# A change to a kernel

A Trainium2 kernel in raw Bass. Each change is traced through the code before it is run; then its result is given, and at the end why.

## The inputs

From the reference program:

~~~python
D_MODEL = 1024
BATCH = 1
SEQ = 256
DEPTH = 1
HEAD_DIM = 64
RWKV_HEADS = 6
RWKV_W = RWKV_HEADS * HEAD_DIM
D_DECAY_LORA = 64
D_AAA_LORA = 64
D_GATE_LORA = 128
RWKV_SPLITS = (RWKV_W, RWKV_W, RWKV_W, D_DECAY_LORA, D_AAA_LORA, D_GATE_LORA)
RWKV_COLS = sum(RWKV_SPLITS)
GN_EPS = 64e-5
NSA_Q_HEADS = 6
NSA_KV_GROUPS = 2
NSA_Q_PER_KV = NSA_Q_HEADS // NSA_KV_GROUPS
NSA_W = NSA_Q_HEADS * HEAD_DIM
NSA_KV_W = NSA_KV_GROUPS * HEAD_DIM
NSA_N_BRANCH = 3
NSA_SPLITS = (NSA_W,) + (NSA_KV_W,) * 6 + (NSA_Q_HEADS * NSA_N_BRANCH,)
NSA_COLS = sum(NSA_SPLITS)
CMP_LEN = 32
CMP_STRIDE = 16
CMP_HIDDEN = 128
SEL_LEN = 64
SEL_TOPK = 16
WINDOW = 512
Q_BLOCK = 64
FORCED_BONUS = 1e3
NEG_INF = -1e30
S5_GROUPS = 16
S5_CH = 16
S5_W = S5_GROUPS * S5_CH
S5_STATE = 64
DT_MIN = 0.001
DT_MAX = 0.1
D_MIX = RWKV_W + NSA_W + S5_W
N_IN = RWKV_COLS + NSA_COLS + S5_W
D_FF = 2816
CONV_W = 3
PLE_DIM = 256
NORM_EPS = 1e-6
DEPTH_2 = 2
N_POOL_LAYERS = DEPTH_2 // 2
ATTN_BLOCK = 128
def setup_inputs(seed=0):
    out = dict(first_inputs(seed))
    for name, value in second_inputs(seed + 1).items():
        if name != "x":
            out[name + "_2"] = value
    return out
def setup_inputs(seed=0):
    import zlib
    import numpy as np
    out = dict(_drawn_inputs(seed))
    spreads = {}
    factors = {'post_mix_norm': 3.738,
     'pre_ffn_norm': 3.498,
     'post_ffn_norm': 4.765,
     'rw_k_k': 7.73,
     'rw_k_a': 4.228,
     'rw_gn_w': 4.828,
     'rw_gn_b': 4.522,
     'cmp_pe_k': 64.0,
     'cmp_pe_v': 8.0,
     's5_lam_re': 64.0,
     's5_lam_im': 25.6,
     's5_log_dt': 26.544,
     's5_b_re': 36.896,
     's5_b_im': 35.752,
     's5_c_re': 36.808,
     's5_c_im': 36.28,
     'conv_b': 3.578,
     'ple_norm': 8.0,
     'ada_b_2': 3.27,
     'norm1_g_2': 7.089,
     'norm2_g_2': 4.892,
     'pool_scale_2': 3.654,
     'kv_norm_g_2': 8.0,
     'kv_ada_b_2': 8.0,
     'ffn_conv_b_2': 8.0}
    for name, (base, spread) in spreads.items():
        noise = np.random.default_rng([zlib.crc32(name.encode()), seed]).standard_normal(out[name].shape)
        drawn = base * np.exp(spread * noise) if base else spread * noise
        out[name] = __import__('jax').numpy.asarray(drawn.astype(out[name].dtype))
    for name, factor in factors.items():
        out[name] = (out[name] * factor).astype(out[name].dtype)
    return out
~~~

## The kernel

This version passes the check below. Parts that the changes do not touch are left out, as marked.

~~~python
import math
from contextlib import ExitStack
import concourse.bass as bass
from concourse import mybir
F32 = mybir.dt.float32
F32R = mybir.dt.float32r
ALU = mybir.AluOpType
ACT = mybir.ActivationFunctionType
AX = mybir.AxisListType
P = 128
T = 256
D = 1024
KT = D // P
FF = 2816
FT = FF // P
HD = 64
BANKS = 8
# ... lines 18 to 23 left out
GN_EPS = 64e-5
MAGIC = 12582912.0
RW_TILES = 11
# ... lines 27 to 41 left out
class Ledger:
    def __init__(self, eng, own):
        self.eng, self.own, self.count, self.open = eng, own, {}, {}
    def emit(self, ins, signal=None, value=None):
        signal = signal or self.own
        ins.then_inc(signal, 1)
        self.count[signal.name] = value or self.count.get(signal.name, 0) + 1
        self.open[signal.name] = (signal, self.count[signal.name])
    def settle(self):
        for signal, value in self.open.values():
            self.eng.wait_ge(signal, value)
        self.open = {}
def two_block_kernel(nc, a, out):
    ctx = ExitStack()
    with ctx:
        sems = {}
        def sem(name):
            if name not in sems:
                sems[name] = ctx.enter_context(nc.semaphore(name))
            return sems[name]
        def sb(name, cols, rows=P):
            return ctx.enter_context(nc.sbuf_tensor(name, [rows, cols], F32))
        def shaped(flat, *dims):
            names = "abcdef"[:len(dims)]
            return flat.rearrange(f"p ({' '.join(names)}) -> p {' '.join(names)}", **dict(zip(names, dims)))
        ident = sb("ident", P)
        ones_mean = sb("ones_mean", P)
        head_ones = sb("head_ones", P)
        head_mean = sb("head_mean", P)
# ... lines 71 to 88 left out
        drv = sb("drv", 32)
        cond = sb("cond", KT)
        mod = sb("mod", 112)
# ... lines 92 to 98 stand in the diff
                if off:
                    brief.enter_context(nc.sbuf_tensor(name + "_offset", [P, off], F32))
                flat = brief.enter_context(nc.sbuf_tensor(name, [P, math.prod(dims)], dtype))
            return shaped(flat, *dims)
        ring = place("ring", 0, F32, SLOTS, SLOT)
        ring_lo = place("ring_lo", 0, F32R, SLOTS, SLOT)
        hn = place("hn", HN, F32, KT, T)
        hn_lo = place("hn_lo", HN, F32R, KT, T)
        hn_hi = place("hn_hi", HN + KT * T, F32R, KT, T)
# ... lines 108 to 120 left out
        zs = at(0, RW_TILES, T)
# ... lines 122 to 159 left out
        W = [at(M0 + 768 * i, 3, T) for i in range(12)]
# ... lines 161 to 174 left out
        eT_lo = parts("eT_lo", 8192, KT, T)
        assert 13312 + FT * T <= HI0
        ct = at(5632, 2, 2, T)
        eT = at(8192, KT, T)
        sqb, yb, eb = eT, at(10240, KT, T), at(0, KT, T)
# ... lines 180 to 186 left out
        hn2 = at(14400, KT, T)
        hn2_lo, hn2_hi = parts("hn2_lo", 14400, KT, T), parts("hn2_hi", 16448, KT, T)
# ... lines 189 to 229 left out
        def col(name, i=0):
            return par[:, row0[name] + i:row0[name] + i + 1]
        def cols(name, n, i=0):
# ... lines 233 to 239 stand in the diff
        def kmaj(w, c0, c1, k0=0, k1=KT):
            return w.rearrange("(k p) n -> p k n", p=P)[:, k0:k1, c0:c1]
        def k256(w, i, k0=0, k1=KT):
# ... lines 243 to 291 left out
        def chunk_view(key):
# ... lines 293 to 297 left out
            return [shaped(flat, *chunk_src[key][0].shape[1:])]
        job_no = {}
        psum_ready = sem("psum_ready")
# ... lines 301 to 308 stand in the diff
            while k < n:
                m = min(n - k, P - (r + k) % P)
                pieces.append((r + k, m, src[k:k + m, :]))
# ... lines 312 to 327 left out
            return KEEP[3] if i == 9 else TM[i]
        @block.tensor
# ... lines 330 to 339 stand in the diff
                if key not in chunk_no:
                    slot = len(chunk_no) % SLOTS
# ... lines 342 to 348 left out
                        pe.wait_ge(sem("lo_ready"), split_no[key] + 1)
# ... lines 350 to 353 left out
                if key in split or key in early:
                    k, n = KT if key in early else chunk_src[key][0].shape[1], 0
                    n = chunk_flat(key)[0].shape[1] // k
                    return [shaped(part, k, n) for part in chunk_flat(key)[1:]]
                return chunk_view(key)
            def copied(job):
# ... lines 360 to 367 stand in the diff
                    n, m = src.shape[0], src.shape[1]
                    last = nc.tensor.transpose(b[0:m, off:off + n], src, ident[0:n, 0:n])
# ... lines 370 to 400 left out
            def first_tiles(rnd, jobs, x, ks=tuple(range(KT))):
                low, high = x
                todo = []
# ... lines 404 to 413 stand in the diff
                    for n, k in enumerate(ks):
                        if t == 0:
                            pe.wait_ge(sem("x_split"), KT * (rnd + 1) + n + 1)
                        last = mm(b, w_hi[:, k, :], low[:, k, :], start=False, stop=(n == KT - 1))
# ... lines 418 to 431 stand in the diff
                    split_tile(*tiles[7], x)
                    return
                b = opened(tiles[7][0])
# ... lines 435 to 447 stand in the diff
            ada_open = []
            def ada_columns():
# ... lines 450 to 476 left out
            mean_square(0, hn)
# ... lines 478 to 483 stand in the diff
            pe.wait_ge(sem("later_in"), later_total)
# ... lines 485 to 757 left out
                copied(("ol", s))
# ... lines 759 to 768 stand in the diff
                copied(("glu", i))
# ... lines 770 to 773 left out
            def ffn(f, first, ms):
# ... lines 775 to 778 left out
                for m in range(4):
                    outs = [opened(("down", f, 2 * m + i)) for i in range(2)]
                    if m == 3:
                        current_job = current[0]
                        b_ms = opened(("ms", ms[0]))
# ... lines 784 to 790 stand in the diff
                        for i in range(2):
# ... lines 792 to 799 left out
                        if c < 2:
                            last.then_inc(sem("down_used"), 1)
# ... lines 802 to 815 stand in the diff
                w = chunk(("pgrp", 0))[0]
# ... lines 817 to 823 left out
            def projections(c):
# ... lines 825 to 838 left out
                if c == 0:
                    pe.wait_ge(sem("x_split"), KT * 9)
# ... lines 841 to 900 left out
            projection(8, "dw", "do", (hn_lo, hn_hi), (8, hn2))
            ffn(2, 9, (9, hn))
            for s in range(2):
# ... lines 904 to 916 stand in the diff
                eng.dma_start(stage[r % P:r % P + m, r // P, :], src).then_inc(signal, 16)
# ... lines 918 to 932 left out
        def _(sp):
# ... lines 934 to 953 left out
        def _(pool):
# ... lines 955 to 1048 left out
            def low_parts(keys):
                for key in keys:
                    raw, low, high = chunk_flat(key)
                    pool.wait_ge(sem("hi_ready"), split_no[key] + 1)
                    led.emit(g.tensor_tensor(low, raw, high.bitcast(F32), ALU.subtract), sem("lo_ready"))
# ... lines 1054 to 1066 left out
        def _(dve):
            led = Ledger(dve, sem("dve_own"))
            v = nc.vector
            take0 = taker(dve)
# ... lines 1071 to 1077 left out
            def take(job):
                modulation_before(job)
                return take0(job)
            def placed(job):
                modulation_before(job)
                dve.wait_ge(*freed(job))
            def tt(o, x, y, op, signal=None, value=None):
                led.emit(v.tensor_tensor(o, x, y, op), signal, value)
            def ts(o, x, s1, op0, s2=None, op1=ALU.bypass, signal=None, value=None):
                led.emit(v.tensor_scalar(o, x, s1, s2, op0, op1) if s2 is not None else
                         v.tensor_scalar(o, x, s1, None, op0), signal, value)
            def stt(o, x, s, y, op0, op1, signal=None, value=None):
                led.emit(v.scalar_tensor_tensor(out=o, in0=x, scalar=s, in1=y, op0=op0, op1=op1), signal, value)
            def copy(o, x, signal=None, value=None):
                led.emit(v.tensor_copy(o, x), signal, value)
            def rec(o, x, signal=None):
                led.emit(v.reciprocal(o, x), signal)
            settle = led.settle
            MUL, ADD, SUB = ALU.mult, ALU.add, ALU.subtract
            def low_part(n, low, x, high):
                dve.wait_ge(sem("x_high"), KT + n + 1)
# ... lines 1099 to 1108 stand in the diff
            def early_low(c):
                raw, low, high = chunk_flat(early[c])
# ... lines 1111 to 1124 stand in the diff
            ts(drv[:, 11:14], cols("w0", 3), 0.5, MUL)
            ts(drv[:, 14:17], cols("a0", 3), 0.5, MUL)
            ts(drv[:, 17:20], cols("k_a", 3), -1.0, MUL, 1.0, ADD, signal=sem("derived"))
            dve.wait_ge(sem("later_in"), later_total)
            copy(shaped(dt_wide[0:8, :], 2, HD), dt_rows[0:8, :].unsqueeze(2).broadcast_to([8, 2, HD]), sem("dt_spread"))
# ... lines 1130 to 1136 left out
            ts(cond_wide[:, :, :], cond[:, :].unsqueeze(2).broadcast_to([P, KT, 32]), 0.5, MUL, signal=sem("cond_ready"))
# ... lines 1138 to 1438 left out
            for s in range(2):
                placed(("ol", s))
# ... lines 1441 to 1468 stand in the diff
                def product(j):
                    u = j % 2
# ... lines 1471 to 1474 left out
                def act_low(j):
                    tt(act_lo[:, j, :], act[:, j, :], act_hi[:, j, :].bitcast(F32), SUB, sem("act_split"))
# ... lines 1477 to 1498 left out
                act_low(FT - 1)
                if f:
# ... lines 1501 to 1519 stand in the diff
                stt(gsc[:, 8 * n:8 * n + 8], mod[:, c0:c0 + 8], 1.0, gn, ADD, MUL, sem("gains"))
# ... lines 1521 to 1528 left out
            for br in (1, 2):
                m = bdist[:, br, :, :]
                ts(m, m.bitcast(mybir.dt.int32), 1.0, ALU.min, FAR, MUL)
# ... lines 1532 to 1552 stand in the diff
                src = pu[:, 2 * gq:2 * gq + 2, :]
                for l in range(gq + 1):
                    sh, o = 2 ** l, pw[:, l % 2]
# ... lines 1556 to 1559 left out
                tt(src, src, inv_count[:, gq, :].unsqueeze(1).broadcast_to([P, 2, T]), MUL)
                settle()
                for i in range(2):
# ... lines 1563 to 1581 stand in the diff
                nk = P * (s + 1)
                if i >= 2:
                    dve.wait_ge(psum_ready, job_no["dp", i - 2, s] + 1)
# ... lines 1585 to 1594 left out
            def dil_out(i):
                hh, s, u = i // 2, i % 2, i % 2
                if s:
                    b = take(("dp", i, 1))
                    if i >= 2:
                        dve.wait_ge(psum_ready, job_no["dy", i - 2] + 1)
# ... lines 1601 to 1605 left out
                ts(dotok[:, s, HD * hh:HD * hh + HD], b[:, 0:HD], dst[:, i % 4, 2:3], MUL,
                   signal=freed(("dy", i))[0], value=freed(("dy", i))[1])
            dil_bias(0)
            for i in range(32):
                if i < 31:
# ... lines 1611 to 1629 stand in the diff
        @block.scalar
        def _(act_):
            led = Ledger(act_, sem("act_own"))
            take0 = taker(act_)
            sum_jobs = sorted((n, job) for job, n in job_no.items() if job[0] == "ada")
            settle = led.settle
            def af(o, x, func=ACT.Identity, signal=None, value=None, **k):
                led.emit(nc.scalar.activation(o, x, func, **k), signal, value)
            def sums_before(job):
                while sum_jobs and sum_jobs[0][0] < job_no[job]:
                    aj = sum_jobs.pop(0)[1]
                    b = take0(aj)
                    if aj[1] >= 2:
                        act_.wait_ge(psum_ready, job_no["adc", aj[1] - 2] + 1)
# ... lines 1644 to 1647 left out
            def reach(job):
                sums_before(job)
                while high_done[0] < len(split_order):
                    n = high_done[0]
                    key = split_order[n]
                    before = [split_order[n - HI_SLOTS]] if n >= HI_SLOTS else []
                    earlier = before + chunk_order[max(0, chunk_no[key] - SLOTS):max(0, chunk_no[key] - SLOTS + 1)]
                    if any(used_at[x] >= job_no[job] for x in earlier) or job_no[job] <= job_no["ol", 1]:
                        break
                    if n == 0:
                        act_.wait_ge(psum_ready, job_no["ol", 1] + 1)
                    for x in before:
                        act_.wait_ge(*chunk_used[x])
                    act_.wait_ge(*chunk_landed[key])
                    raw, _, high = chunk_flat(key)
                    af(high, raw, ACT.Identity, sem("hi_ready"))
                    high_done[0] += 1
            def take(job):
                reach(job)
                return take0(job)
            def gone(job):
                reach(job)
                act_.wait_ge(*freed(job))
            def high_part(x_hi, x, **k):
                af(x_hi, x, ACT.Identity, sem("x_high"), **k)
            act_.wait_ge(sem("stage_clear"), 2)
            stage_rows(act_, soon[1::2], sem("soon_in"))
            def sqrt_table():
                settle()
# ... lines 1677 to 1689 stand in the diff
                    act_.wait_ge(*chunk_used[early[c - 2]])
                act_.wait_ge(*chunk_landed[early[c]])
                raw, _, high = chunk_flat(early[c])
                af(high, raw, ACT.Identity, sem("early_hi"))
            stage_rows(act_, later[1::2], sem("later_in"))
            act_.dma_start(dt_rows[0:8, :], a["s5_log_dt"].rearrange("l (j g) -> (l j) g", g=2)).then_inc(sem("later_in"), 16)
# ... lines 1696 to 1704 stand in the diff
            act_.wait_ge(sem("s5_lr"), 1)
            af(s5v[:, 2, :], s5v[:, 1, :], ACT.Exp)
            act_.wait_ge(sem("s5_angle"), 1)
            af(s5v[:, 7, :], s5v[:, 5, :], ACT.Sin, sem("theta_ready"))
            af(s5v[:, 8, :], s5v[:, 6, :], ACT.Sin, sem("theta_ready"))
            act_.wait_ge(sem("derived"), 1)
            def rw(i):
                b = take(("rw", i))
                af(zs[:, i, :], b[:, 0:T], ACT.Identity, sem("shift_own"), scale=omm(i))
# ... lines 1714 to 1732 left out
            jobs = [(rw, i) for i in range(11)] + [(q_, i) for i in range(3)]
# ... lines 1734 to 1760 left out
            def nsa_exp(i):
# ... lines 1762 to 1765 left out
                for br in range(2):
                    af(nsc[:, u, br, 0:nk], nsc[:, u, br, 0:nk], ACT.Exp, sem("nsa_probs") if br else None,
                       bias=nst[:, i % 4, 0, br:br + 1], accum_out=nst[:, i % 4, 1, br:br + 1])
# ... lines 1769 to 1776 left out
            for i in range(12):
# ... lines 1778 to 1806 left out
                elif i == 8:
                    reach(("kks", 2))
                    act_.wait_ge(sem("kk_rec"), 1)
                    af(W[5], W[5], ACT.Sqrt, sem("kk_root"))
# ... lines 1811 to 1817 left out
            for s in range(2):
# ... lines 1819 to 1830 left out
                af(zs[:, 0:3, s * P:s * P + P], shaped(b[:, 0:384], 3, P), ACT.Identity, *freed(("ol", s)))
            for c in range(3):
# ... lines 1833 to 1858 stand in the diff
                parts = ("ug", "uu") if f == 0 else ("ug",)
                def own(j):
                    for x, nm in enumerate(parts):
                        b = take((nm, f, j))
                        if j >= 2:
                            act_.wait_ge(*((sem("act_ready"), j - 1) if f == 0 else freed(("uu", f, j - 2))))
                        w, bc = W0 + 2 * n + 22 * x + j, B0 + 22 * x + j
                        af(ct[:, j % 2, x, :], b[:, 0:T], ACT.Identity, sem("conv_own"), scale=par[:, w:w + 1],
                           bias=par[:, bc:bc + 1])
                def gated(j):
                    act_.wait_ge(*freed(("ug", f, j)))
                    t = ct[:, j % 2, 0, :]
                    af(t, t, ACT.Gelu_apprx_tanh if f == 0 else ACT.Silu, sem("gate_act"))
                for j in range(FT):
                    own(j)
                    if j:
                        gated(j - 1)
                gated(FT - 1)
            out_squares([("out", m) for m in range(8)], yb)
# ... lines 1878 to 1915 stand in the diff
                    for i in range(2):
                        b = take(("dk", c, br, i))
                        yield af(dk[:, u, 2 * br + i, :], b[:, 0:T], ACT.Identity, *freed(("dk", c, br, i)))
# ... lines 1919 to 1922 left out
                for br in range(3):
                    for i in range(2):
                        b = take(("dq", c, br, i))
                        yield af(dq[:, u, 2 * br + i, :], b[:, 0:T], ACT.Identity, *freed(("dq", c, br, i)),
                                 scale=0.125)
            for _ in projected(0):
                pass
            def dil_exp(i):
# ... lines 1931 to 1933 left out
                act_.wait_ge(sem("dil_max"), i + 1)
                af(dsc[:, u, 0:n], dsc[:, u, 0:n], ACT.Exp, sem("dil_probs"), bias=dst[:, i % 4, 0:1],
                   accum_out=dst[:, i % 4, 1:2])
            dil_exp(0)
            for i in range(32):
                b = take(("dp", i, 0))
                if i >= 2:
                    act_.wait_ge(psum_ready, job_no["dy", i - 2] + 1)
# ... lines 1942 to 1946 left out
                for _ in range(proj_share(i)):
                    next(coming, None)
            for j in range(4):
# ... lines 1950 to 1959 stand in the diff
            for s in range(2):
                b = take(("fin", 2 * s + 1))
                af(outt[:, s, 512:1024], b, ACT.Identity, *freed(("fin", 2 * s + 1)))
# ... lines 1963 to 1984 left out
~~~

## The check

Each version is built for the chip and then run in the instruction-level simulator with its race detector on. The run must end, and the outputs must be finite and agree with the reference within bounds. A version can fail by a data race, a semaphore race, a deadlock, NaN or inf, wrong values, a read of memory that it has not written, or a refusal by the build. The simulator fills memory that was never written with NaN and refuses most reads of bytes that still belong to an earlier tile. The race detector takes semaphore waits and drains, with what follows from them, as order. Queue order serves between TensorE's matmuls and transposes, except in the row-tile case below; on another engine it does not order a compute instruction's write after an earlier compute instruction's read, whatever the distance. It also counts as data races, when nothing orders them, two engines on one PSUM bank and 32-partition quadrant, reads included; two matmuls from different row tiles of one tiling mode into one bank and quadrant; and two Pool instructions in which different Q7 cores both read or both write the same 16 partitions, the cores being counted from each operand's start partition. A wait on an engine's compute instruction covers its earlier compute instructions. Most reads of SBUF or PSUM bytes last written under another tensor's name are refused, padding included.

## Change 1, to the kernel above

~~~diff
--- before.py
+++ after.py
@@ -92,7 +92,7 @@
         gsc = sb("gsc", 40)
         pT = shaped(sb("pT", 2 * T), 2, T)
         h = shaped(sb("h", KT * T), KT, T)
-        rs = shaped(sb("rs", 3 * T), 3, T)
+        rs = sb("rs", 16)
         HN, ARENA0, ARENA = SLOTS * SLOT, SLOTS * SLOT + 2 * KT * T, 27520
         def place(name, off, dtype, *dims):
             with ExitStack() as brief:
@@ -233,7 +233,8 @@
             return par[:, row0[name] + i:row0[name] + i + n]
         omm, hw0, ha0, omka = (lambda i: drv[:, i:i + 1]), (lambda i: drv[:, 11 + i:12 + i]), \
             (lambda i: drv[:, 14 + i:15 + i]), (lambda i: drv[:, 17 + i:18 + i])
-        eps_col = drv[:, 20:21]
+        eps_col, gn_eps_col = drv[:, 20:21], drv[:, 22:23]
+        gn_small = shaped(sb("gn_small", 24), 2, 3, 2, 2)
         def mc(layer, which, i):
             j = 48 * layer + 8 * which + i
             return mod[:, j:j + 1]
@@ -301,8 +302,30 @@
         bank_free = [sem(f"bank_free{b}") for b in range(BANKS)]
         def bank_of(job):
             return banks[:, job_no[job] % BANKS, :]
+        free_rank = {}
+        def given_back(job):
+            if job[0] in ("wd", "xs"):
+                i = job[1]
+                if i in (1, 3):
+                    return (sem("h_ready"), KT) if i == 1 else (sem("x_split"), KT * 4)
+                if i == 4:
+                    return sem("eb_scaled"), KT
+                if i == 9:
+                    return sem("hn_ready"), KT
+                if i == 7:
+                    return sem("x_split"), KT * (9 if job[0] == "wd" else 8)
+                return sem("x_split"), KT * {0: 1, 2: 3, 5: 5, 6: 7, 8: 11}[i]
+            if job[0] == "pg":
+                return sem("h_ready"), 2 * KT + job[1] + 1
+            if job[0] == "pp":
+                return sem("x_split"), KT * 5 + job[1] + 1
+            if job[0] == "dt":
+                return sem("x_split"), KT * 9 + 2 * job[1] + 2
+            if job[0] == "gw":
+                return sem("x_split"), KT + 6 + job[1]
+            return None
         def freed(job):
-            return bank_free[job_no[job] % BANKS], job_no[job] // BANKS + 1
+            return given_back(job) or (bank_free[job_no[job] % BANKS], free_rank[job])
         pieces = []
         for name, src in vecs:
             r, n, k = row0[name], src.shape[0], 0
@@ -330,10 +353,15 @@
         def _(pe):
             landed_count = [0] * SLOTS
             current = [None]
+            job_list, ranks = [], [0] * BANKS
             def opened(job):
                 n = job_no[job] = len(job_no)
+                job_list.append(job)
                 if n >= BANKS:
-                    pe.wait_ge(bank_free[n % BANKS], n // BANKS)
+                    pe.wait_ge(*freed(job_list[n - BANKS]))
+                if not given_back(job):
+                    ranks[n % BANKS] += 1
+                    free_rank[job] = ranks[n % BANKS]
                 current[0] = job
                 return banks[:, n % BANKS, :]
             def chunk(key):
@@ -360,8 +388,8 @@
                 pe.wait_ge(*freed(job))
             def mm(o, l, r, start=True, stop=True, **k):
                 return nc.tensor.matmul(o, l, r, start=start, stop=stop, **k)
-            def close(ins):
-                ins.then_inc(psum_ready, 1)
+            def close(ins, jobs=1):
+                ins.then_inc(psum_ready, jobs)
             def turn(job, pieces):
                 b, off = opened(job), 0
                 for src in pieces:
@@ -404,10 +432,9 @@
                 for job, key, c0 in jobs:
                     b = opened(job)[:, 0:T]
                     todo.append((b, [v[:, :, c0:c0 + P] for v in chunk(key)]))
-                for t, (b, (w_lo, w_hi)) in enumerate(todo):
-                    for n, k in enumerate(ks):
-                        if t == 0:
-                            pe.wait_ge(sem("x_high"), KT * (rnd + 1) + n + 1)
+                for n, k in enumerate(ks):
+                    pe.wait_ge(sem("x_high"), KT * (rnd + 1) + n + 1)
+                    for b, (w_lo, w_hi) in todo:
                         mm(b, w_hi[:, k, :], high[:, k, :], start=(n == 0), stop=False)
                         mm(b, w_lo[:, k, :], high[:, k, :], start=False, stop=False)
                 for t, (b, (_, w_hi)) in enumerate(todo):
@@ -418,14 +445,26 @@
                     close(last)
             def mean_square_of(i, b, sq, ks):
                 for k in ks:
-                    if k % 2 == 0:
-                        pe.wait_ge(sem("squares"), 4 * i + k // 2 + 1)
-                    last = mm(b[:, 0:T], ones_mean[:, :], sq[:, k, :], start=(k == 0), stop=(k == KT - 1))
+                    if k % 2 == 0 or k == KT - 1:
+                        pe.wait_ge(sem("squares"), 5 * i + (1, 1, 2, 2, 3, 3, 4, 5)[k])
+                    for s in range(2):
+                        last = mm(b[:, s:s + 1], sq[:, k, s * P:s * P + P], ones_mean[:, 0:1],
+                                  start=(k == s == 0), stop=(k == KT - 1), skip_group_check=True)
                 if ks[-1] == KT - 1:
                     close(last)
-            def projection(rnd, name, key, x, ms=None, ks=tuple(range(KT))):
+            def spread(i, scratch=True):
+                for x in range(3 if scratch else 0):
+                    opened(("xs", i, x))
+                b = opened(("wd", i))
+                pe.wait_ge(sem("rs_small"), i + 1)
+                for s in range(2):
+                    last = mm(b[:, s * P:s * P + P], rs[:, 2 + s:3 + s].broadcast_to([P, P]), ident[:, :])
+                close(last, 4 if scratch else 1)
+            def projection(rnd, name, key, x, ms=None, ks=tuple(range(KT)), then=None):
                 tiles = [((name, m), (key, m // 2), 128 * (m % 2)) for m in range(8)]
                 first_tiles(rnd, tiles[:4], x, ks)
+                if then:
+                    then()
                 for t in tiles[4:7]:
                     split_tile(*t, x)
                 if ms is None:
@@ -435,13 +474,14 @@
                 current_job = current[0]
                 b_ms = opened(("ms", ms[0]))
                 current[0] = current_job
-                mean_square_of(ms[0], b_ms, ms[1], (0, 1, 2, 3))
+                mean_square_of(ms[0], b_ms, ms[1], (0, 1, 2, 3, 4, 5))
                 w = chunk(tiles[7][1])
                 for k in range(KT):
                     last = three_passes(b[:, 0:T], [v[:, k, 128:256] for v in w], [v[:, k, :] for v in x],
                                         k == 0, k == KT - 1)
                 close(last)
-                mean_square_of(ms[0], b_ms, ms[1], (4, 5, 6, 7))
+                mean_square_of(ms[0], b_ms, ms[1], (6, 7))
+                spread(ms[0])
             def mean_square(i, sq):
                 mean_square_of(i, opened(("ms", i)), sq, tuple(range(KT)))
             ada_left = list(range(28))
@@ -478,6 +518,7 @@
             pe.wait_ge(sem("stage_clear"), 2)
             pe.wait_ge(sem("soon_in"), soon_total)
             turn(("par", 0), [stage[:, i, :] for i in range(3)])
+            spread(0)
             xz = (hn_lo, hn_hi)
             zt = [(("rw", i) if i < 11 else ("q", i - 11), ("in", i // 2), 128 * (i % 2)) for i in range(14)]
             first_tiles(-1, zt[:2], xz)
@@ -759,10 +800,21 @@
             for c in range(3):
                 b = opened(("gm", c))
                 close(mm(b[:, 0:T], head_mean[:, :], zs[:, c, :]))
+            b = opened(("gv",))
             for c in range(3):
                 pe.wait_ge(sem("gn_sq"), c + 1)
-                b = opened(("gv", c))
-                close(mm(b[:, 0:T], head_mean[:, :], zs[:, 3 + c, :]))
+                for s in range(2):
+                    o = 2 * (2 * c + s)
+                    last = mm(b[:, o:o + 2], zs[:, 3 + c, s * P:s * P + P], head_mean[:, 0::HD])
+            close(last)
+            pe.wait_ge(sem("gn_rec"), 1)
+            for c in range(3):
+                b = opened(("gw", c))
+                for s in range(2):
+                    for p in range(2):
+                        last = mm(b[p * HD:p * HD + HD, s * P:s * P + P],
+                                  gn_small[:, 1, c, s, p:p + 1].broadcast_to([P, HD]), ident[:, :])
+                close(last)
             ada(28)
             ada_columns()
             for i in range(2):
@@ -784,7 +836,7 @@
                         current[0] = current_job
                     for c in range(3):
                         if m == 3 and c:
-                            mean_square_of(ms[0], b_ms, ms[1], (2 * c - 2, 2 * c - 1))
+                            mean_square_of(ms[0], b_ms, ms[1], (0, 1, 2, 3) if c == 1 else (4, 5))
                         key = ("down", f, m, c)
                         w = chunk(key)
                         n = chunk_src[key][0].shape[1]
@@ -802,14 +854,17 @@
                             down_used[0] += 1
                             chunk_used[key] = (sem("down_used"), down_used[0])
                             used_at[key] = job_no["down", f, 2 * m] - 0.5
-                mean_square_of(ms[0], b_ms, ms[1], (4, 5, 6, 7))
+                mean_square_of(ms[0], b_ms, ms[1], (6, 7))
+                spread(ms[0], f < 2)
             mean_square(2, hn)
+            spread(2)
             ffn(0, 1, (3, sqb))
             for m in range(8):
                 tile(("pl", m), ("ple", 0), 128 * m, pT, kts=2)
             mean_square(4, sqb)
-            projection(2, "pg", "pleg", (hn_lo, hn_hi))
+            projection(2, "pg", "pleg", (hn_lo, hn_hi), then=lambda: spread(4, False))
             mean_square(5, hn)
+            spread(5)
             projection(3, "pi", "pin", (hn_lo, hn_hi))
             for m in range(8):
                 b = opened(("pp", m))
@@ -904,13 +959,18 @@
                 for f in range(2):
                     for k in range(4):
                         if s == 0:
-                            pe.wait_ge(sem("hn_ready"), 16 + 4 * f + k + 1)
+                            pe.wait_ge(sem("hn_ready"), 4 * f + k + 1)
                     turn(("fin", 2 * s + f), [hn[:, 4 * f + k, s * P:s * P + P] for k in range(4)])
         def taker(eng):
             def take(job):
                 eng.wait_ge(psum_ready, job_no[job] + 1)
                 return bank_of(job)
             return take
+        def norm_slots(i):
+            if ("xs", i, 0) not in job_no:
+                return []
+            return [bank_of(("xs", i, x))[:, 0:T] for x in range(3)]
+        second_slot = [bank_of(("wd", 7))[:, T:2 * T]]
         SMALL = 16 * 13
         def stage_rows(eng, some, signal):
             for r, m, src in some:
@@ -1099,10 +1159,32 @@
                 tt(low, x, high.bitcast(F32), SUB, sem("x_split"))
             led.emit(v.memset(stage[:, :, :], 0.0), sem("stage_clear"))
             led.emit(v.memset(eps_col, EPS), sem("stage_clear"))
+            led.emit(v.memset(gn_eps_col, GN_EPS))
+            def own_done(n):
+                dve.wait_ge(sem("dve_own"), n)
             def norm_scale(i):
                 placed(("ms", i))
-                rec(rs[:, 1, :], rs[:, 0, :])
-                settle()
+                rec(rs[:, 2:4], rs[:, 0:2], sem("rs_small"))
+                return take(("wd", i))[:, 0:T], norm_slots(i)
+            def scaled_parts(i, gain, rnd, high, low, signal, shift=None, slots=None):
+                wide, x = slots or norm_scale(i)
+                n = len(x)
+                for step in range(KT + n - 1):
+                    if step < KT:
+                        k = step
+                        if k >= n:
+                            dve.wait_ge(sem("x_split"), KT * (rnd + 1) + k - n + 1)
+                        stt(x[k % n], h[:, k, :], gain(k), wide, MUL, MUL, signal)
+                    if step >= n - 1:
+                        k = step - n + 1
+                        y = x[k % n]
+                        dve.wait_ge(sem("x_high"), KT * (rnd + 1) + k + 1)
+                        if shift is None:
+                            tt(low[:, k, :], y, high[:, k, :].bitcast(F32), SUB, sem("x_split"))
+                        else:
+                            stt(low[:, k, :], y, mod[:, shift + k:shift + k + 1], high[:, k, :].bitcast(F32), ADD, SUB,
+                                sem("x_split"))
+                return wide, x
             for j in range(4):
                 b = take(("xT", j))
                 copy(h[:, 2 * j:2 * j + 2, :], shaped(b, 2, T), *freed(("xT", j)))
@@ -1111,14 +1193,13 @@
                 dve.wait_ge(sem("early_hi"), c + 1)
                 tt(low, raw, high.bitcast(F32), SUB, sem("early_lo"))
             early_low(0)
-            norm_scale(0)
+            placed(("ms", 0))
+            rec(rs[:, 2:4], rs[:, 0:2], sem("rs_small"))
             b = take(("par", 0))
             copy(par[:, 0:384], b[:, 0:384], *freed(("par", 0)))
             settle()
-            for k in range(KT):
-                stt(hn[:, k, :], h[:, k, :], col("pre_mix", k), rs[:, 1, :], MUL, MUL, sem("hn_ready"))
-            for k in range(KT):
-                low_part(k - KT, hn_lo[:, k, :], hn[:, k, :], hn_hi[:, k, :])
+            scaled_parts(0, lambda k: col("pre_mix", k), -1, hn_hi, hn_lo, sem("x_scaled"),
+                         slots=(take(("wd", 0))[:, 0:T], norm_slots(0)))
             early_low(1)
             settle()
             ts(drv[:, 0:11], cols("mu", 11), -1.0, MUL, 1.0, ADD)
@@ -1441,28 +1522,46 @@
             for c in range(3):
                 b = take(("gm", c))
                 tt(zs[:, c, :], zs[:, c, :], b[:, 0:T], SUB, *freed(("gm", c)))
+            placed(("gv",))
+            rec(gn_small[:, 1], gn_small[:, 0], sem("gn_rec"))
+            gw = [take(("gw", c))[:, 0:T] for c in range(3)]
             for c in range(3):
-                b = take(("gv", c))
-                ts(zs[:, 6 + c, :], b[:, 0:T], GN_EPS, ADD, signal=freed(("gv", c))[0], value=freed(("gv", c))[1])
-                settle()
-                rec(zs[:, 6 + c, :], zs[:, 6 + c, :], sem("gn_rec"))
+                stt(gw[c], zs[:, c, :], col("gn_w", c), gw[c], MUL, MUL)
+            settle()
             for c in range(3):
-                dve.wait_ge(sem("gn_root"), c + 1)
-                stt(zs[:, c, :], zs[:, c, :], col("gn_w", c), zs[:, 6 + c, :], MUL, MUL)
-                settle()
-                stt(zs[:, c, :], zs[:, c, :], col("gn_b", c), W[11][:, c, :], ADD, ADD)
-                settle()
-                tt(hn[:, c, :], zs[:, c, :], W[10][:, c, :], MUL, sem("mix_rw"))
+                stt(gw[c], gw[c], col("gn_b", c), W[11][:, c, :], ADD, ADD)
+            settle()
             for c in range(3):
-                low_part(5 + c, hn_lo[:, c, :], hn[:, c, :], hn_hi[:, c, :])
+                tt(gw[c], gw[c], W[10][:, c, :], MUL, sem("mix_rw"))
+            for c in range(3):
+                low_part(5 + c, hn_lo[:, c, :], gw[c], hn_hi[:, c, :])
             def add_normed(i, gain, y):
-                norm_scale(i)
+                wide, x = norm_scale(i)
+                scaled = []
+                for k in range(KT + 1):
+                    if k < KT:
+                        if k >= 3:
+                            dve.wait_ge(sem("h_ready"), k - 2)
+                        stt(x[k % 3], y[:, k, :], col(gain, k), wide, MUL, MUL)
+                        scaled.append(led.count["dve_own"])
+                    if k:
+                        own_done(scaled[k - 1])
+                        tt(h[:, k - 1, :], h[:, k - 1, :], x[(k - 1) % 3], ADD, sem("h_ready"))
+            def add_normed_split(i, gain, y, rnd, high, low):
+                wide, x = norm_scale(i)
+                scaled = []
                 for k in range(KT + 2):
-                    settle()
                     if k < KT:
-                        stt(y[:, k, :], y[:, k, :], col(gain, k), rs[:, 1, :], MUL, MUL)
+                        if k >= 3:
+                            dve.wait_ge(sem("x_split"), KT * (rnd + 1) + k - 2)
+                        stt(x[k % 3], y[:, k, :], col(gain, k), wide, MUL, MUL)
+                        scaled.append(led.count["dve_own"])
+                    if 1 <= k <= KT:
+                        own_done(scaled[k - 1])
+                        tt(x[(k - 1) % 3], h[:, k - 1, :], x[(k - 1) % 3], ADD, sem("h_ready"))
                     if k >= 2:
-                        tt(h[:, k - 2, :], h[:, k - 2, :], y[:, k - 2, :], ADD, sem("h_ready"))
+                        dve.wait_ge(sem("h_copied"), k - 1)
+                        tt(low[:, k - 2, :], x[(k - 2) % 3], high[:, k - 2, :].bitcast(F32), SUB, sem("x_split"))
             def ffn(f):
                 W0, B0, n = (row0["conv_w"], row0["conv_b"], 44) if f == 0 else \
                     (row0["fconv_w"] + 66 * (f - 1), row0["fconv_b"] + 22 * (f - 1), 22)
@@ -1501,19 +1600,10 @@
                     for m in range(8):
                         b = take(("down", f, m))
                         stt(h[:, m, :], b[:, 0:T], mc(f - 1, 5, m), h[:, m, :], MUL, ADD, *freed(("down", f, m)))
-            def modulated(n, rnd, x, low, high, shift):
-                for k in range(KT):
-                    stt(x[:, k, :], h[:, k, :], gsc[:, 8 * n + k:8 * n + k + 1], rs[:, 1, :], MUL, MUL, sem("x_scaled"))
-                for k in range(KT):
-                    dve.wait_ge(sem("x_high"), KT * (rnd + 1) + k + 1)
-                    stt(low[:, k, :], x[:, k, :], mod[:, shift + k:shift + k + 1], high[:, k, :].bitcast(F32), ADD, SUB,
-                        sem("x_split"))
+            def modulated(i, n, rnd, low, high, shift, **k):
+                return scaled_parts(i, lambda k: gsc[:, 8 * n + k:8 * n + k + 1], rnd, high, low, sem("x_scaled"), shift, **k)
             add_normed(1, "post_mix", yb)
-            norm_scale(2)
-            for k in range(KT):
-                stt(hn[:, k, :], h[:, k, :], col("pre_ffn", k), rs[:, 1, :], MUL, MUL, sem("hn_ready"))
-            for k in range(KT):
-                low_part(8 + k, hn_lo[:, k, :], hn[:, k, :], hn_hi[:, k, :])
+            scaled_parts(2, lambda k: col("pre_ffn", k), 1, hn_hi, hn_lo, sem("x_scaled"))
             for n, (l, sc, gn) in enumerate(((0, 1, cols("norm1", 8)), (0, 4, cols("norm2", 8)), (2, 1, cols("kv_norm", 8)),
                                              (1, 1, cols("norm1", 8, 8)), (1, 4, cols("norm2", 8, 8)))):
                 c0 = 48 * l + 8 * sc
@@ -1532,21 +1622,26 @@
             settle()
             for br in (1, 2):
                 tt(bdist[:, br, :, :], bdist[:, br, :, :], dist[:, :, :], ALU.max)
-            add_normed(3, "post_ffn", yb)
+            add_normed_split(3, "post_ffn", yb, 2, hn_hi, hn_lo)
+            placed(("ms", 4))
+            rec(rs[:, 2:4], rs[:, 0:2], sem("rs_small"))
+            wide = take(("wd", 4))[:, 0:T]
             for k in range(KT):
-                low_part(16 + k, hn_lo[:, k, :], h[:, k, :], hn_hi[:, k, :])
-            norm_scale(4)
-            for k in range(KT):
-                stt(eb[:, k, :], eb[:, k, :], col("ple_norm", k), rs[:, 1, :], MUL, MUL)
-            settle()
-            for m in range(8):
-                placed(("pg", m))
-                stt(yb[:, m, :], yb[:, m, :], 1.0, eb[:, m, :], ADD, MUL)
-            settle()
-            for m in range(8):
-                stt(h[:, m, :], yb[:, m, :], 0.5, h[:, m, :], MUL, ADD, sem("h_ready"))
-            norm_scale(5)
-            modulated(0, 3, hn, hn_lo, hn_hi, 0)
+                stt(eb[:, k, :], eb[:, k, :], col("ple_norm", k), wide, MUL, MUL, sem("eb_scaled"))
+            dve.wait_ge(sem("h_copied"), KT)
+            settle()
+            gated = []
+            for m in range(KT + 1):
+                if m < KT:
+                    dve.wait_ge(sem("pg_act"), m + 1)
+                    g = bank_of(("pg", m))[:, 0:T]
+                    stt(g, g, 1.0, eb[:, m, :], ADD, MUL)
+                    gated.append((g, led.count["dve_own"]))
+                if m:
+                    g, n = gated[m - 1]
+                    own_done(n)
+                    stt(h[:, m - 1, :], g, 0.5, h[:, m - 1, :], MUL, ADD, sem("h_ready"))
+            modulated(5, 0, 3, hn_lo, hn_hi, 0)
             for gq in range(4):
                 for i in range(2):
                     placed(("pi", 2 * gq + i))
@@ -1563,19 +1658,17 @@
                     tt(pu[:, 2 * gq + i, :], src[:, i, :], pu[:, 2 * gq + i, :], SUB, sem("pooled"))
                 settle()
             for m in range(8):
-                placed(("pp", m))
-                low_part(32 + m, eT_lo[:, m, :], eT[:, m, :], hn_hi[:, m, :])
+                dve.wait_ge(sem("pp_scaled"), m + 1)
+                low_part(32 + m, eT_lo[:, m, :], bank_of(("pp", m))[:, T:2 * T], hn_hi[:, m, :])
             for m in range(8):
                 b = take(("po", m))
                 stt(h[:, m, :], b[:, 0:T], mc(0, 2, m), h[:, m, :], MUL, ADD, *freed(("po", m)))
             settle()
-            norm_scale(6)
-            modulated(1, 5, hn, hn_lo, hn_hi, 24)
+            modulated(6, 1, 5, hn_lo, hn_hi, 24)
             ffn(1)
             settle()
-            norm_scale(7)
-            modulated(2, 6, hn, hn_lo, hn_hi, 96)
-            modulated(3, 7, hn2, hn2_lo, hn2_hi, 48)
+            wide, _ = modulated(7, 2, 6, hn_lo, hn_hi, 96)
+            modulated(7, 3, 7, hn2_lo, hn2_hi, 48, slots=(wide, second_slot))
             slopes48 = dilated_slopes(48)
             def dil_bias(i):
                 hh, s, u = i // 2, i % 2, i % 2
@@ -1611,19 +1704,18 @@
                     dil_bias(i + 1)
                 dil_out(i)
             for m in range(8):
-                placed(("dt", m // 2))
-                low_part(64 + m, hn_lo[:, m, :], hn[:, m, :], hn_hi[:, m, :])
+                dve.wait_ge(sem("x_high"), KT * 9 + m // 2 * 2 + 2)
+                low_part(64 + m, hn_lo[:, m, :], take(("dt", m // 2))[:, (m % 2) * T:(m % 2) * T + T], hn_hi[:, m, :])
             for m in range(8):
                 b = take(("dw", m))
                 stt(h[:, m, :], b[:, 0:T], mc(1, 2, m), h[:, m, :], MUL, ADD, *freed(("dw", m)))
             settle()
-            norm_scale(8)
-            modulated(4, 9, hn, hn_lo, hn_hi, 72)
+            modulated(8, 4, 9, hn_lo, hn_hi, 72)
             ffn(2)
             settle()
-            norm_scale(9)
+            wide, _ = norm_scale(9)
             for k in range(KT):
-                stt(hn[:, k, :], h[:, k, :], col("final", k), rs[:, 1, :], MUL, MUL, sem("hn_ready"))
+                stt(hn[:, k, :], h[:, k, :], col("final", k), wide, MUL, MUL, sem("hn_ready"))
             for s in range(2):
                 b = take(("fin", 2 * s))
                 copy(outt[:, s, 0:512], b, *freed(("fin", 2 * s)))
@@ -1677,13 +1769,18 @@
                 af(drv[:, 21:22], eps_col, ACT.Sqrt)
             def squares(dst_, after):
                 sqrt_table()
-                for f in range(4):
-                    after(2 * f)
-                    after(2 * f + 1)
-                    af(dst_[:, 2 * f:2 * f + 2, :], h[:, 2 * f:2 * f + 2, :], ACT.Square, sem("squares"))
+                for k0, k1 in ((0, 2), (2, 4), (4, 6), (6, 7), (7, 8)):
+                    for k in range(k0, k1):
+                        after(k)
+                    af(dst_[:, k0:k1, :], h[:, k0:k1, :], ACT.Square, sem("squares"))
             def root(i):
-                b = take(("ms", i))
-                af(rs[:, 0, :], b[:, 0:T], ACT.Sqrt, *freed(("ms", i)), bias=eps_col)
+                b = take0(("ms", i))
+                af(rs[:, 0:2], b[:, 0:2], ACT.Sqrt, *freed(("ms", i)), bias=eps_col)
+            def high_parts(i, n, high, bias=lambda k: None, slots=None):
+                x = slots or norm_slots(i)
+                for k in range(KT):
+                    act_.wait_ge(sem("x_scaled"), KT * n + k + 1)
+                    high_part(high[:, k, :], x[k % len(x)], **({} if bias(k) is None else {"bias": bias(k)}))
             squares(hn, lambda k: act_.wait_ge(*freed(("xT", k // 2))))
             def early_high(c):
                 if c >= 2:
@@ -1696,9 +1793,7 @@
             early_high(0)
             early_high(1)
             root(0)
-            for k in range(KT):
-                act_.wait_ge(sem("hn_ready"), k + 1)
-                high_part(hn_hi[:, k, :], hn[:, k, :])
+            high_parts(0, 0, hn_hi)
             af(cond[:, :], cols("c", 8), ACT.Tanh, sem("cond_tanh"), scale=0.5)
             act_.wait_ge(*freed(("par", 1)))
             af(s5v[:, 0, :], cols("log_dt", 8), ACT.Exp, sem("s5_dt"))
@@ -1833,26 +1928,23 @@
                 reach(("gm", c))
                 act_.wait_ge(*freed(("gm", c)))
                 af(zs[:, 3 + c, :], zs[:, c, :], ACT.Square, sem("gn_sq"))
-            reach(("gv", 2))
-            for c in range(3):
-                act_.wait_ge(sem("gn_rec"), c + 1)
-                af(zs[:, 6 + c, :], zs[:, 6 + c, :], ACT.Sqrt, sem("gn_root"))
-            reach(("gv", 2))
+            sqrt_table()
+            b = take0(("gv",))
+            af(gn_small[:, 0].rearrange("p a b c -> p (a b c)"), b[:, 0:12], ACT.Sqrt, *freed(("gv",)), bias=gn_eps_col)
+            reach(("gw", 2))
             for c in range(3):
                 act_.wait_ge(sem("mix_rw"), c + 1)
-                high_part(hn_hi[:, c, :], hn[:, c, :])
+                high_part(hn_hi[:, c, :], bank_of(("gw", c))[:, 0:T])
             def out_squares(jobs, y):
                 sqrt_table()
                 for k, job in enumerate(jobs):
                     b = take(job)
-                    af(sqb[:, k, :], b[:, 0:T], ACT.Square, sem("squares") if k % 2 else None)
+                    af(sqb[:, k, :], b[:, 0:T], ACT.Square, sem("squares") if k % 2 or k == 6 else None)
                     af(y[:, k, :], b[:, 0:T], ACT.Identity, *freed(job))
             def h_at(n):
                 return lambda k: act_.wait_ge(sem("h_ready"), 8 * n + k + 1)
-            def modulate(n, high, x, sh):
-                for k in range(KT):
-                    act_.wait_ge(sem("x_scaled"), 8 * n + k + 1)
-                    high_part(high[:, k, :], x[:, k, :], bias=mod[:, sh + k:sh + k + 1])
+            def modulate(i, n, high, sh, slots=None):
+                high_parts(i, n, high, lambda k: mod[:, sh + k:sh + k + 1], slots)
             def ffn(f):
                 W0, B0, n = (row0["conv_w"], row0["conv_b"], 44) if f == 0 else \
                     (row0["fconv_w"] + 66 * (f - 1), row0["fconv_b"] + 22 * (f - 1), 22)
@@ -1878,38 +1970,38 @@
             root(1)
             squares(hn, h_at(0))
             root(2)
-            for k in range(KT):
-                act_.wait_ge(sem("hn_ready"), 8 + k + 1)
-                high_part(hn_hi[:, k, :], hn[:, k, :])
+            high_parts(2, 1, hn_hi)
             ffn(0)
             out_squares([("down", 0, m) for m in range(8)], yb)
             root(3)
+            x = norm_slots(3)
             for k in range(KT):
                 act_.wait_ge(sem("h_ready"), 8 + k + 1)
-                high_part(hn_hi[:, k, :], h[:, k, :])
+                high_part(hn_hi[:, k, :], x[k % 3])
+                af(h[:, k, :], x[k % 3], ACT.Identity, sem("h_copied"))
             out_squares([("pl", m) for m in range(8)], eb)
             root(4)
             for m in range(8):
                 b = take(("pg", m))
-                af(yb[:, m, :], b[:, 0:T], ACT.Tanh, *freed(("pg", m)), scale=0.5)
+                af(b[:, 0:T], b[:, 0:T], ACT.Tanh, sem("pg_act"), scale=0.5)
             squares(hn, h_at(2))
             root(5)
-            modulate(0, hn_hi, hn, 0)
+            modulate(5, 2, hn_hi, 0)
             for m in range(8):
                 b = take(("pi", m))
                 af(pu[:, m, :], b[:, 0:T], ACT.Identity, *freed(("pi", m)))
             for m in range(8):
                 b = take(("pp", m))
                 high_part(hn_hi[:, m, :], b[:, 0:T], scale=col("pool_scale", m))
-                af(eT[:, m, :], b[:, 0:T], ACT.Identity, *freed(("pp", m)), scale=col("pool_scale", m))
+                af(b[:, T:2 * T], b[:, 0:T], ACT.Identity, sem("pp_scaled"), scale=col("pool_scale", m))
             squares(hn, lambda k: gone(("po", k)))
             root(6)
-            modulate(1, hn_hi, hn, 24)
+            modulate(6, 3, hn_hi, 24)
             ffn(1)
             squares(hn, lambda k: gone(("down", 1, k)))
             root(7)
-            modulate(2, hn_hi, hn, 96)
-            modulate(3, hn2_hi, hn2, 48)
+            modulate(7, 4, hn_hi, 96)
+            modulate(7, 5, hn2_hi, 48, second_slot)
             def projected(c):
                 u = c % 2
                 for br in range(3):
@@ -1950,10 +2042,9 @@
                 b = take(("dt", j))
                 for k in range(2):
                     high_part(hn_hi[:, 2 * j + k, :], b[:, k * T:k * T + T])
-                af(hn[:, 2 * j:2 * j + 2, :], shaped(b, 2, T), ACT.Identity, *freed(("dt", j)))
             squares(hn2, lambda k: gone(("dw", k)))
             root(8)
-            modulate(4, hn_hi, hn, 72)
+            modulate(8, 6, hn_hi, 72)
             ffn(2)
             squares(hn, lambda k: gone(("down", 2, k)))
             root(9)
~~~

### Trace

1. Hunks, in order.
- `rs` shrinks from `3 * T` to 16 columns. `gn_eps_col` is `drv[:, 22:23]`, and `gn_small` is a new 24-column tensor.
- `given_back` and `free_rank` replace the division rule for bank release. `close(ins, jobs)` can raise `psum_ready` by 4.
- `first_tiles` runs k outermost. Mean squares become two token columns, and `spread` widens them again through `ident`.
- Group norm gets `gv`, `gn_small` and `gw`.
- DVE keeps scaled values in PSUM slots `xs`/`wd`, and ACT reads them there. `pg`, `pp` and `dt` banks serve as scratch.
- `hn_ready`, `x_scaled` and `squares` are recounted.

2. Bank ranks. `opened` waits `freed(job_list[n - BANKS])`, and a job without `given_back` takes the next rank of its bank. If job 3 is ordinary, job 11 is `xs` and job 19 is ordinary, the ranks on bank 3 are 1, none, 2. Only ordinary jobs raise `bank_free`, so job 19 signals 2. The old `*freed` calls for `pg`, `pp` and `dt` are replaced, by `pg_act`, `pp_scaled` and nothing.

3. Does `psum_ready` stay equal to job number plus one? `spread` opens three `xs` and one `wd`, and `close(last, 4)` adds four on the final matmul. With `scratch=False` it adds one. In `projection`, tile 7 closes before `ms`, as they were opened. The counts agree. The Trainium skill tells of compute increments by 1 and names no refusal of 4 on one matmul; a small doubt stays.

4. `x_split` values.
- Norm 0 gives 1–8, round 0 gives 9–16, norm 2 gives 17–24, norm 3 gives 25–32, norm 5 gives 33–40.
- `pp` gives 41–48, norm 6 gives 49–56, norm 7 gives 57–64 and then 65–72, `dt` gives 73–80, norm 8 gives 81–88.
- `given_back` asks KT times 1, 3, 4, 5, 7, 8 or 9, and 11: equal. `gw` asks 14, 15, 16, matching `low_part(5 + c)`. `dt` j asks 74, 76, 78, 80.

5. Other counters. `h_ready` runs 1–8, 9–16, 17–24; `wd` 1 asks 8 and `pg` m asks 17+m. `x_scaled` consumers use n = 0 to 6 in the producers' order. `hn_ready` is left only at the end, and the PE wait lost its 16. `rs_small` is raised once per norm, 0 to 9, and `spread(i)` asks i+1.

6. Squares: `out_squares` signals at k = 1, 3, 5, 6, 7. `squares` signals after 2, 4, 6, 7 and 8 columns. PE asks 1, 2, 3, 4, 5 at k = 0, 2, 4, 6, 7. Norm 3 starts at 15 either way. Does an early request block? In `projection`, k up to 5 is asked after tile 6 is issued, and needs only tiles 0–5. In `ffn`, columns 4 and 5 belong to m = 2, finished before.

7. Mean-square matmuls: `start=(k == s == 0)` sets first_mm once. It clears the bank's bits, so the k = 0, s = 1 matmul finds its bit clear and overwrites; k = 1 to 7 add to both columns. The skill's PSUM page allows this for disjoint columns. `spread` uses first_mm twice, but neither half accumulates, and the data of the first half stay. `out[m, n]` is the sum over k of rs[k] times ident[k, n], which is rs[n].

8. PSUM inputs. The PSUM page says a second PSUM tensor input of one VectorE instruction reads as zeros. In `scaled_parts` the inputs are `h` and `wide`, then `y` and `high` from SBUF. `stt(gw[c], zs, ..., gw[c])`, `stt(g, g, 1.0, eb)` and `tt(x, h, x)` each have one. The rule holds everywhere printed.

9. `scaled_parts`, n = 3. At step 0 DVE writes slot 0. At step 2 it reads slot 0 after `x_high` reaches 1, so ACT has finished with that bank. At step 3 it rewrites slot 0 after `x_split` reaches 1. At step 9 the last low part, k = 7, goes out. With `second_slot`, n = 1: write, wait for `x_high`, read, then wait for `x_split`; the `wide` half of that bank is touched only by DVE, after ACT's read has signalled. No bank is shared at one moment.

10. `add_normed_split`: ACT takes `h_ready` 8+k+1, writes `hn_hi`, then `h`, and raises `h_copied`. DVE's read of `h` came before that `h_ready`. Its low part waits `h_copied`, which covers the earlier `high_part`. Slot 0 is rewritten at k = 3 after `x_split` 25. Each in-place pass waits `own_done`. `out_squares` over `pl` writes `sqb` and `eb`, not `yb`.

11. `hn` and `hn_lo` share bytes. Could `squares(hn, h_at(2))` overwrite `hn_lo` while PE reads it? `h_ready` 17 now comes after two `pg` tiles, but ACT has first taken `pg` 0 to 7, so PE is past those reads. The same bytes go to `hn_lo` only after `wd` is taken, behind the mean-square matmuls.

12. Bank deadlock. Say wd 4 is job p. `pg` 7 is p+4 and waits for `pg` 0, meaning `h_ready` 17; DVE needs `pg_act` 2 for it, from closed tiles. The third `xs` of norm 5 is p+8 and waits `eb_scaled`. `pl` 4 waits `x_split` 32, whose ACT part precedes the `pl` takes. All of these end.

13. Roots and `rs`. `root` uses `take0`, skipping `reach`; the next `take` performs the conversions, and nothing printed between needs them. Root 4 overwrites `rs[:, 0:2]` after ACT saw norm 3's `h_ready`, which follows rec 3. Rec 4 follows the take of `wd` 3.

14. Group norm. `gv` columns 2(2c+s)+p fill 0 to 11, as `gn_small` is shaped; `head_mean[:, 0::HD]` picks columns 0 and 64. `gw` writes partitions 0–63 and 64–127, column tiles of one row tile. ACT reads `gw[c]` after `mix_rw`, and DVE after `x_high`. The memset of `gn_eps_col` is an early DVE instruction, covered by later waits on DVE.

15. `dt` and `pp`: DVE asks `x_high` 74, 76, 78, 80, after both ACT reads of a bank. `pp` scales into `b[:, T:2 * T]` and signals; the DVE read follows.

16. Where does `gn_small` lie? `place` opens its tensors in a `brief` stack that closes, and `sb("gn_small", 24)` stands after the printed `place` calls. Without a reservation held in `ctx`, it would get the bytes of `ring`, giving a race with weight DMAs. The lines between (108–120, 122–159, 189–229), where such a reservation would stand, are left out, so this stays open as the largest risk. `drv` column 22 has no other printed user.

17. Weighing. Every printed count, wait, operand and bank release closes. The riskiest new access in printed logic is ACT's read of a PSUM slot beside DVE's rewrite, closed by `dve.wait_ge(sem("x_high"), KT * (rnd + 1) + k + 1)`. The late allocation of `gn_small` is undecided; if it overlaps the ring, a data race would be met first. The forecast is a pass, held with moderate confidence.

Verdict before the run: it passes the check (chance of passing: 57 in 100).

### Result

The version failed with a data race.

~~~text
RaceCondition: Single-core race (core 0)
WRITE(gn_small) without proper synchronization with prior op WRITE(ring_lo) which is Pool instruction #184, but this WRITE is only synchronized with Pool instructions through #183.
Prior Instruction I-12353 :  PL TensorTensor wait:S[hi_ready]>=1 out=[dt.float32r@ring_lo_set:[[12288, 128], [1, 2048]]] in=[dt.float32@ring_set:[[12288, 128], [1, 2048]], dt.float32@ring_hi_set:[[8192, 128], [1, 2048]]] op=AluOpType.subtract  update:S[lo_ready]++1
Current Instruction I-16321 : ACT Activation wait:S[psum_ready]>=287 out=[dt.float32@gn_small_set:[[24, 128], [1, 12]]] in=[dt.float32@banks_set+3072:[[4096, 128], [1, 12]], dt.float32@drv_set+22:[[32, 128], [1, 1]], 1, 0] func=ActivationFunctionType.Sqrt  update:S[bank_free6]++1
~~~

## Trying a fix

Step 16 found this fault: `gn_small` is allocated after the `place` calls and shares bytes with the ring. ACT's write of its 12 columns, I-16321, meets Pool instruction #184's `ring_lo` write; ACT is synchronized only through #183. `gn_small` needs bytes allocated before `place`, beside `rs`.

~~~diff
--- before.py
+++ after.py
@@ -94,4 +94,5 @@
         h = shaped(sb("h", KT * T), KT, T)
         rs = sb("rs", 16)
+        gn_small = shaped(sb("gn_small", 24), 2, 3, 2, 2)
         HN, ARENA0, ARENA = SLOTS * SLOT, SLOTS * SLOT + 2 * KT * T, 27520
         def place(name, off, dtype, *dims):
@@ -235,5 +236,4 @@
             (lambda i: drv[:, 14 + i:15 + i]), (lambda i: drv[:, 17 + i:18 + i])
         eps_col, gn_eps_col = drv[:, 20:21], drv[:, 22:23]
-        gn_small = shaped(sb("gn_small", 24), 2, 3, 2, 2)
         def mc(layer, which, i):
             j = 48 * layer + 8 * which + i
~~~

Allocated before `place`, `gn_small` stays live in `ctx`, so the ring and arena begin behind it and the overlap is gone. Space is no concern: `rs` and `gn_small` take 40 columns where `rs` took 768. Shape and uses are unchanged. The risk is a second fault after group norm, in the PSUM slots or bank releases of the later norms, which the run had not necessarily reached. The printed counts close, so a pass is more likely than not. Chance of passing: 72 in 100.

The patched version passed the check.

The run confirms the overlap and the repair: the race is gone, and no second fault showed in the simulator (the patched version was not run on a chip). The patch cures the fault by giving `gn_small` bytes of its own and adds no wait. It gives up no overlap and no part of the change. Its two hunks form one move, so neither was tested alone.

## Why change 1 failed

The deciding rule comes from the code: `sb` holds its bytes in `ctx` for good, while `place` frees its own on return, so a later `sb` call can be given bytes in use by the ring. Before the change, the printed `sb` calls stood ahead of `place`, and group norm kept its scales in `zs`. A chip would likely be harmed as well: group-norm scales would replace weight low parts, or the reverse (not run).

The trace in hindsight. Step 16 reached the fault, then left it open: "Without a reservation held in `ctx`, it would get the bytes of `ring`". Step 17 still forecast a pass, so a reservation that no printed line shows was in effect assumed.

The printed code pointed the other way. Every other `sb` call printed stands before the `place` calls, and only the new one stands after. The patched version moves nothing but this allocation and keeps all the rest of the change.

Step 16 expected weight DMAs as the partner in the race. The message names Pool's subtraction into `ring_lo`, another writer of the same ring.

To carry over. When a change adds a lasting allocation in a kernel that overlays buffers through briefly opened allocations, check whether it stands before or after them: after, it may take the overlaid bytes, and no wait written for either tensor alone need order the two names.
